# Two-layer transformer with differential attention, gated convolution and product-key experts

A Trainium2 kernel in raw Bass, and a series of changes to it. Each change is traced through the code, then its result is given.

The kernel runs four windows of 128 tokens, two layers over two token blocks, and each window has 128 expert slots. For each slot the Pool gathers one expert row into a ring, the Vector engine forms its dot product, ScalarE turns that into a gated weight and a diagonal, and TensorE uses the diagonal to accumulate the value half. Most of the other work (projections, attention or convolution, and the top-16 ranking of keys) runs as side steps, each due at a slot number and taken by `along`. Counting semaphores such as `v_used`, `idx_ready`, `best_ready` and `best_exp` order the engines, and the `Pool` class numbers the uses of PSUM bank pairs. `idx` and `gates` hold two windows, so window n overwrites the columns of window n-2.

## The inputs

The reference program's inputs, by name, type and shape:

~~~text
x: float32 [1, 256, 1024]
rel_bias: float32 [32, 8]
norm_mix: float32 [2, 1024]
norm_ffn: float32 [2, 1024]
attn_w_qkv: float32 [1, 1024, 3072]
attn_q_gain: float32 [1, 64]
attn_k_gain: float32 [1, 64]
attn_lam_q1: float32 [1, 64]
attn_lam_k1: float32 [1, 64]
attn_lam_q2: float32 [1, 64]
attn_lam_k2: float32 [1, 64]
attn_sub_gain: float32 [1, 128]
attn_w_o: float32 [1, 1024, 1024]
conv_w_in: float32 [1, 1024, 3072]
conv_w: float32 [1, 3, 1024]
conv_w_out: float32 [1, 1024, 1024]
sgu_w_in: float32 [0, 1024, 2048]
sgu_v_gain: float32 [0, 1024]
sgu_w_s: float32 [0, 8, 128, 128]
sgu_b_s: float32 [0, 8, 128]
sgu_w_out: float32 [0, 1024, 1024]
peer_w_q: float32 [2, 1024, 2048]
peer_keys: float32 [2, 8, 2, 128, 128]
peer_u: float32 [2, 16384, 1024]
peer_v: float32 [2, 16384, 1024]
~~~

## The kernel

This version passes the check below. Parts that the changes do not touch are left out, as marked.

~~~python
import math
from contextlib import ExitStack
import numpy as np
import concourse.bass as bass
from concourse import mybir
F32 = mybir.dt.float32
U32 = mybir.dt.uint32
ALU = mybir.AluOpType
ACT = mybir.ActivationFunctionType
AX = mybir.AxisListType
P = 128
D = 1024
SEQ = 256
DEPTH = 2
KT = D // P
HEADS = 8
DH = 64
BUCKETS = 32
MAX_DIST = 128
PH = 8
TOPK = 16
NKEYS = 128
EXPERTS = NKEYS * NKEYS
SLOTS = PH * TOPK
RING = 8
SPLIT = 2
WINDOWS = DEPTH * (SEQ // P)
ALL = WINDOWS * SLOTS
CHUNK = 512
EPS = 1e-6
LAM_INIT = 0.8 - 0.6 * math.exp(-0.3 * 0)
LOW = -3.0e38
MASKED = -1.0e30
def bucket_of_distance():
# ... lines 35 to 37 left out
    nf = np.maximum(n, 1).astype(np.float32)
    large = exact + (np.log(nf / exact) / math.log(MAX_DIST / exact) * (BUCKETS - exact)).astype(np.int32)
    row = np.where(n < exact, n, np.minimum(large, BUCKETS - 1))
    return np.where(dist < 0, BUCKETS, row)
CONSTS = {}
for _name, _size in (("ident", P), ("iota", TOPK), ("gain_mix", DEPTH * KT), ("gain_ffn", DEPTH * KT), ("qk_gain", 2),
                     ("sub_gain", 1), ("taps", 3 * KT), ("lam", 4 * DH)):
    CONSTS[_name] = (sum(size for _, size in CONSTS.values()), _size)
CONST_COLUMNS = sum(size for _, size in CONSTS.values())
def steady_of(n):
    start = (n - 1) * SLOTS
    return {name: start + at for name, at in AT[n].items()}
AT = (
    {},
    dict(q0=12, k0=28, q1=31, k1=58,
         logits0=30, bias0=31, max0=35, exp0=36, diff0=40, turn0=43, values0=47,
         logits1=60, bias1=61, max1=65, exp1=66, diff1=71, turn1=74, values1=78,
         norm0=58, norm1=80, gain=54, y0=62, y1=86, out00=72, out10=83, out01=88, out11=92, h0=92, f0=94, h1=96, f1=98, scale=97,
         wq0=98, wq1=106, wq2=114, wq3=122),
    dict(x=2, in2=6, in4=16, in3=26, in5=36, in0=46, in1=56, z0=25, z1=45, turn_z0=27, turn_z1=47, turn_g0=57, turn_g1=67,
         conv0=38, conv1=50, gain=67, times0=60, times1=69, out00=70, out10=75, out01=79, out11=83, h0=83, f0=85, h1=87, f1=89,
         scale=88, wq0=92, wq1=106, wq2=161, wq3=188),
    dict(x=2, in3=6, in5=15, in2=24, in4=42, in0=51, in1=69, z0=51, z1=25, turn_z0=53, turn_z1=27, turn_g0=62, turn_g1=80,
         conv0=61, conv1=31, gain=80, times0=68, times1=82, out00=77, out10=82, out01=87, out11=91, h0=91, f0=93, h1=95, f1=97,
         scale=96, wq0=98, wq1=108, wq2=132, wq3=156),
)
SECOND_HEAD = 0
FIRST_NORM = 8
LATE_RANK_PROJECT = {1: 0, 2: 34, 3: 59}
QUERY_ORDER = {1: (2, 3, 1, 0)}
RANK_AT = {(0, 3): 75, (1, 2): 133, (1, 3): 149}
HALF = KT // 2
RANK_PIECES = {(0, 1): 1.5, (0, 2): 1.5, (0, 3): 1.25, (1, 0): 2, (2, 0): 1.25, (2, 2): 1.15, (2, 3): 1.15, (3, 0): 1.5}
LATE_IN_PROJECT = {2: 9, 1: 17, 5: 26, 3: 43}
LATE_NORM = {2: 24, 1: 27, 3: 54}
SHARED = {(1, "in", 0), (1, "in", 4), (1, "in", 5), (1, "out", 0), (1, "wq", 0), (1, "wq", 1),
          (3, "in", 1), (3, "in", 2), (3, "in", 3), (3, "in", 5), (3, "out", 0), (3, "out", 1), (3, "wq", 1), (3, "wq", 2), (3, "wq", 3)}
PARTS = 2
DEEP = KT // PARTS
WARM = 3
def chunk_of(n, what, c):
    return QUERY_ORDER[n][c] if what == "wq" and n in QUERY_ORDER else c
def pieces(n, c):
    return RANK_PIECES.get((n, c), 1)
def ranked_at(n, c):
    if (n, c) in RANK_AT:
        return RANK_AT[n, c]
    return 13 + (steady_of(n)[f"wq{c}"] if n else LATE_RANK_PROJECT[c])
def gates_from(n, c):
    return int(15 / pieces(n, c)) + 1
class Pool:
    def __init__(self, banks, written, read):
        self.banks, self.written, self.read = banks, written, read
        self.number = {}
    def begin(self, key):
        self.number[key] = len(self.number)
    def bank(self, key):
        return self.banks[self.number[key] % 2]
    def read_sem(self, key):
        return self.read[self.number[key] % 2]
    def written_sem(self, key):
        return self.written[self.number[key] % 2]
    def times(self, key):
        return self.number[key] // 2
def along(sides, slot):
    for side in sides:
        while side["due"] is not None and side["due"] <= slot:
            side["due"] = next(side["steps"], None)
def begun(*steps):
    return [{"steps": s, "due": 0} for s in steps]
def build(nc, consts, x_rows, x_cols, bias_rows, ffn_rows, w_qkv, w_o, conv_w_in, conv_w_out, peer_w_q, peer_keys, peer_uv, out):
    with ExitStack() as ctx:
        def sb(name, shape, dt=F32):
            return ctx.enter_context(nc.sbuf_tensor(name, shape, dt))
        def psum(name):
            return ctx.enter_context(nc.psum_tensor(name, [P, 512], F32))
        def sem(name):
            return ctx.enter_context(nc.semaphore(name))
# ... lines 116 to 120 left out
        def of_const(name):
            at, size = CONSTS[name]
            return const[:, at:at + size]
# ... lines 124 to 126 left out
        lam4 = of_const("lam").rearrange("p (i d) -> p i d", i=4)
        ring = sb("ring", [P, RING, 2 * D])
        stream = sb("stream", [P, KT * CHUNK])
        kept = sb("kept", [P, 2, KT * CHUNK])
# ... lines 131 to 141 left out
        attn = scratch[:, 0:D].rearrange("p (i k) -> p i k", i=4)
        aT = scratch[:, D:2 * D].rearrange("p (b i q) -> p b i q", b=2, i=4)
        zT = kT[:, 0:KT * (P + 2)].rearrange("p (c t) -> p c t", c=KT)
        kTh = kT[:, 0:HEADS * SEQ].rearrange("p (b h t) -> p b h t", b=2, h=HEADS)
        qT = sb("qT", [P, 4, P])
        keysT = sb("keysT", [P, 2 * PH, NKEYS])
        score = sb("score", [P, 2, 4, NKEYS])
        pick = sb("pick", [P, 4 * TOPK, TOPK])
        cand = pick[:, 0:2 * TOPK, :].rearrange("p (j a) c -> p j a c", j=2)
        top = sb("top", [P, PH, TOPK])
        top_i = sb("top_i", [P, PH, TOPK], U32)
        top_f = sb("top_f", [P, PH, TOPK])
        kept_slice = sb("kept_slice", [P, CHUNK])
        best = sb("best", [P, PH, TOPK])
        best_e = sb("best_e", [P, 2, TOPK])
        best_s = sb("best_s", [P, 2])
        pos = sb("pos", [P, 2, TOPK], U32)
        pos2 = sb("pos2", [P, 2, 2, TOPK], U32)
        pos_f = sb("pos_f", [P, 2, 2, TOPK])
        row_f = sb("row_f", [P, 2, 2, TOPK])
        idx_f = sb("idx_f", [P, 2, TOPK])
        idx = sb("idx", [P, 2 * SLOTS], U32)
        gates = sb("gates", [P, 2 * SLOTS])
        idx_last = sb("idx_last", [P, 2, SPLIT], U32)
        stat = sb("stat", [P, 8])
        total = sb("total", [P, 1])
        root = sb("root", [P, 8])
        root_t = sb("root_t", [P, 8])
        scale_mix = sb("scale_mix", [P, WINDOWS])
        scale_ffn = sb("scale_ffn", [P, WINDOWS])
        mx = sb("mx", [P, 2, 8])
        sums = sb("sums", [P, 2, 8])
        lam_s = sb("lam_s", [P, 2])
        neg_lam = sb("neg_lam", [P, 1])
        gains = sb("gains", [P, 2])
        dots = sb("dots", [P, RING])
        gelu = sb("gelu", [P, RING])
        weight = sb("weight", [P, RING])
        diag = sb("diag", [P, RING, P])
        acc = [psum("acc0"), psum("acc1")]
        def pool_of(name, banks=None):
            return Pool(banks or [psum(f"{name}0"), psum(f"{name}1")], [sem(f"{name}_written{i}") for i in range(2)],
                        [sem(f"{name}_read{i}") for i in range(2)])
# ... lines 185 to 208 left out
        gains_made = sem("gains_made")
        lam_sum = sem("lam_sum")
        lam_exp = sem("lam_exp")
        q_normed = sem("q_normed")
        k_normed = sem("k_normed")
        logit_max = sem("logit_max")
        exps = sem("exps")
        attn_ready = sem("attn_ready")
        y_ready = sem("y_ready")
        yT_ready = sem("yT_ready")
        z_ready = sem("z_ready")
        score_used = sem("score_used")
        idx_ready = sem("idx_ready")
        best_ready = sem("best_ready")
        best_exp = sem("best_exp")
        uv_in = [sem(f"uv_in{i}") for i in range(RING)]
        v_last_in = [sem(f"v_last_in{i}") for i in range(SPLIT)]
        dot_done = sem("dot_done")
        gelu_done = sem("gelu_done")
        weight_ready = sem("weight_ready")
        diag_ready = sem("diag_ready")
        v_used = sem("v_used")
        acc_read = sem("acc_read")
        out_done = sem("out_done")
        dve_step = sem("dve_step")
        out_dram = out.rearrange("a (b p) d -> (a b) p d", p=P)
        uv_dram = peer_uv.rearrange("l e d -> (l e) d")
        half_dram = peer_uv.rearrange("l e (s d) -> (l e s) d", s=2)
        in_dram = [w_qkv[0], conv_w_in[0]]
        out_w_dram = [w_o[0], conv_w_out[0]]
        STREAM = 0
        places = {STREAM: stream[:, :], 6: spare[:, :], 7: kept[:, 0, :], 8: kept[:, 1, :], 9: kept_work, 10: ring[:, 6:8, :].rearrange("p r d -> p (r d)")}
        HOLES, SLICES = 11, 12
# ... lines 242 to 244 left out
        slices = [(rows1[:, CHUNK:4 * CHUNK], 0, 3), (kT[:, KT * (P + 2):KT * (P + 2) + 2 * CHUNK], 3, 2), (rows[:, CHUNK:2 * CHUNK], 5, 1),
                  (kept_slice[:, :], 6, 1), (score[:, 1, :, :].rearrange("p j k -> p (j k)"), 7, 1)]
        scattered = {place: [part[:, i * CHUNK:(i + 1) * CHUNK] for part, _, count in parts for i in range(count)]
                     for place, parts in ((HOLES, holes), (SLICES, slices))}
        for i in range(4):
# ... lines 250 to 260 left out
        FIRST_ROWS, LATER_ROWS = (2, 3, 6, 7, 4, 5, 0, 1), (2, 3, 4, 5, 0, 1)
        row_of = [FIRST_ROWS[s % RING] if s < SLOTS else LATER_ROWS[(s - SLOTS) % len(LATER_ROWS)] for s in range(ALL)]
        row_before = [max((r for r in range(s) if row_of[r] == row_of[s]), default=None) for s in range(ALL)]
        row_count = [row_of[:s + 1].count(row_of[s]) for s in range(ALL)]
        def ring_at(s):
            return row_of[s]
        def slot(s):
            return ring[:, row_of[s], :], uv_in[row_of[s]], 16 * row_count[s]
        def in_order(n):
            return sorted(range(6), key=lambda c: AT[n][f"in{c}"])
        def gated_order(n):
            return sorted(range(2), key=lambda c: AT[n][f"z{c}"])
        def gated_count(n, c):
            return 2 * (n - 2) + gated_order(n).index(c) + 1
        def values_pool(n):
            return ss if n else ff
# ... lines 277 to 282 left out
        def score_of(n, c):
            return score[:, c % 2 if n < 2 else 0, :, :]
        def mixed_rows(n, c):
            if n == 0:
                return rows[:, c * CHUNK:(c + 1) * CHUNK] if c < 3 else rows1[:, 0:CHUNK]
            return rows1[:, c * CHUNK:(c + 1) * CHUNK]
        def held(n, what, c):
            if (n, what, c) in SHARED:
                return held_at[n - 1, what, chunk_of(n, what, c)]
            return held_at[n, what, c]
        def reader_after(n, what, c):
            return next(((n + 1, what, later) for later in range(6) if (n + 1, what, later) in SHARED and chunk_of(n + 1, what, later) == c), None)
# ... lines 295 to 299 left out
        def copied(eng, pool, *keys):
            for key in keys:
                eng.wait_ge(pool.read_sem(key), pool.times(key) + 1)
        def written(eng, pool, key):
            eng.wait_ge(pool.written_sem(key), pool.times(key) + 1)
        block = ctx.enter_context(nc.Block())
        @block.tensor
        def _(pe):
# ... lines 308 to 312 left out
            def wait_weights(n, what, c, k):
# ... lines 314 to 328 left out
                elif k == 0:
                    pe.wait_ge(w_in[place], 16 * (before + 1))
            def project_part(pool, n, what, c, src, ks, columns=slice(0, CHUNK), part=""):
                width = columns.stop - columns.start
                key = (n, what + part, c)
# ... lines 334 to 343 left out
            def project(pool, n, what, c, src, at, ks=range(KT)):
                for i, k in enumerate(ks):
                    yield at + i
                    project_part(pool, n, what, c, src, (k,))
# ... lines 348 to 352 left out
            def tiles(src, first, count=4):
                return [src[:, (first + j) * P:(first + j + 1) * P] for j in range(count)]
            def turn_qk(n, what, c):
                pe.wait_ge(q_normed if what == "q" else k_normed, 2 * n + c + 1)
                transpose4((n, what, c), tiles(mixed_rows(n, c if what == "q" else 2 + c), 0))
# ... lines 358 to 367 left out
            def turn_attention(n, c, kb):
                pe.wait_ge(attn_ready, 2 * n + c + 1)
                transpose4((n, "attn", 2 * c + kb), [attn[:, i, kb * P:(kb + 1) * P] for i in range(4)])
# ... lines 371 to 381 left out
            def turn_y(n, c):
                pe.wait_ge(y_ready, 2 * n + c + 1)
                transpose4((n, "y", c), tiles(rows, 4 * c))
            def turn_h(n, what, c):
# ... lines 386 to 389 left out
                transpose4((n, what, c), tiles(h[:, n % 2, :], 4 * c))
            def turn_queries(n, c, part="", js=range(2)):
                copied(pe, pp, (n, "wq" + part, c))
                transpose4((n, "qt" + part, c), tiles(query_rows(n, c), 2 * js[0], 2 * len(js)))
            def score_keys(n, c, part="", js=range(2)):
                pe.wait_ge(keys_in, 16 * (n // 2 + 1))
                copied(pe, tt, (n, "qt" + part, c))
# ... lines 397 to 489 left out
            def late(c):
                yield from rank(0, c, LATE_RANK_PROJECT[c])
            def late_input(c):
                yield from project(pp, 1, "in", c, xT1, LATE_IN_PROJECT[c])
            def turn_late(what, c):
                yield steady_of(1)[f"{what}{c}"]
                turn_qk(1, what, c)
# ... lines 497 to 508 left out
            def turn_mixed(c):
                yield steady_of(1)[f"y{c}"]
                turn_y(1, c)
# ... lines 512 to 526 left out
            def experts(n, c):
                yield from rank(n, c, steady_of(n)[f"wq{c}"])
            def gated_input(n):
                at = steady_of(n)
                for c in range(2):
                    yield at["x"] + c
                    turn_h(n, "x", c)
                for i, c in enumerate(in_order(n)):
                    for half in range(2):
                        yield at[f"in{c}"] + HALF * half
                        if i == 0:
                            copied(pe, tt, (n, "x", half))
                        yield from project(pp, n, "in", c, xTm[n % 2], at[f"in{c}"] + HALF * half, range(HALF * half, HALF * (half + 1)))
# ... lines 540 to 578 left out
        def _(sp):
            def matrix_of(n, what, c):
                return {"in": in_dram[n // 2], "out": out_w_dram[n // 2], "wq": peer_w_q[n // 2]}[what][chunk_of(n, what, c)]
            def last_reader(n, what, c):
                if reader_after(n, what, c):
                    return reader_after(n, what, c)
                return n, "wqb" if (n, what, c) == (0, "wq", 0) else what, c
# ... lines 586 to 597 left out
            def load_stream(n, what, c, before, previous):
                size = DEEP * CHUNK
                for part in range(PARTS):
                    if previous is not None and part < PARTS - 1:
                        sp.wait_ge(part_used, (PARTS - 1) * (before - 1) + part + 1)
                    elif previous is not None:
                        written(sp, pp, last_reader(*previous))
                    sp.dma_start(stream[:, part * size:(part + 1) * size],
                                 matrix_of(n, what, c)[:, part * size:(part + 1) * size]).then_inc(part_in[part], 16)
            def load_holes(parts, columns):
                for part, k, count in parts:
                    sp.dma_start(part, columns[:, k * CHUNK:(k + count) * CHUNK]).then_inc(holes_in, 16)
            def load_slices(columns):
                sp.wait_ge(score_used, 8)
                written(sp, tt, (1, "qt", 3))
                for part, k, count in slices:
                    sp.dma_start(part, columns[:, k * CHUNK:(k + count) * CHUNK]).then_inc(slices_in, 16)
            load_first()
            previous = {}
# ... lines 617 to 633 left out
                    sp.dma_start(places[place], matrix_of(n, what, c)).then_inc(w_in[place], 16)
                if (n, what, c) == (0, "wq", 1):
                    written(sp, pp, (0, "out", 1))
                    load_holes(holes[0:2], matrix_of(1, "in", 2))
                previous[place] = n, what, c
            for b in range(2):
                for c in range(2 - b):
                    sp.wait_ge(h_finished, 2 * (2 + b) + c + 1)
                    sp.dma_start(out_dram[b][:, c * CHUNK:(c + 1) * CHUNK], h[:, b, c * CHUNK:(c + 1) * CHUNK]).then_inc(out_done, 16)
            sp.wait_ge(out_done, 64)
        @block.gpsimd
        def _(pool):
            pool.wait_ge(const_in, 16)
            pool.wait_ge(x_cols_in[1], 16)
            nc.gpsimd.tensor_tensor(xT1, xT1, gain_mix[:, 0:KT].unsqueeze(2).to_broadcast([P, KT, P]), ALU.mult).then_inc(x1_scaled, 1)
            for n in range(WINDOWS):
                for k in range(SLOTS):
                    s = n * SLOTS + k
                    if s < 2:
                        pool.wait_ge(idx_ready, s + 1)
                    elif s == TOPK // 2:
                        pool.wait_ge(idx_ready, 3)
                    elif k % TOPK == 0:
                        pool.wait_ge(idx_ready, s // TOPK + 3)
                    if s < RING:
                        if ring_at(s) < 2:
                            written(pool, ff, (1, "in", 4))
                        elif ring_at(s) < 4:
                            written(pool, pp, (0, "in", 3))
                        elif ring_at(s) < 6:
                            written(pool, ff, (1, "in", 0))
                        else:
                            written(pool, pp, (0, "wqb", 0))
                    else:
                        pool.wait_ge(v_used, row_before[s] + 1)
                    dst, landed, _ = slot(s)
                    at = s % (2 * SLOTS)
                    if s < ALL - SPLIT:
                        nc.gpsimd.indirect_dma_start(dst, None, uv_dram, bass.IndirectOffsetOnAxis(idx[:, at:at + 1], 0)).then_inc(landed, 16)
                    else:
                        last = s - ALL + SPLIT
                        nc.gpsimd.indirect_dma_start(dst[:, 0:D], None, half_dram, bass.IndirectOffsetOnAxis(idx_last[:, 0, last:last + 1], 0)).then_inc(landed, 16)
            for s in range(ALL - SPLIT, ALL):
                dst, _, _ = slot(s)
                last = s - ALL + SPLIT
                nc.gpsimd.indirect_dma_start(dst[:, D:], None, half_dram, bass.IndirectOffsetOnAxis(idx_last[:, 1, last:last + 1], 0)).then_inc(v_last_in[s - ALL], 16)
        @block.scalar
        def _(act):
            def copy(pool, key, dst, scale=1.0):
                written(act, pool, key)
                width = 1
                for size in dst.shape[1:]:
                    width *= size
                src = pool.bank(key)[:, 0:width]
                if len(dst.shape) == 3:
                    src = src.rearrange("p (a c) -> p a c", a=dst.shape[1])
                nc.scalar.activation(dst, src, ACT.Copy, scale=scale).then_inc(pool.read_sem(key), 1)
            def copy_scaled(key, dst, columns):
                written(act, tt, key)
                for j in range(4):
                    ins = nc.scalar.activation(dst[:, j, :], tt.bank(key)[:, j * P:(j + 1) * P], ACT.Copy, scale=columns[:, j:j + 1])
                    if j < 3 and key[0:2] == (0, "f"):
                        ins.then_inc(f_column_copied, 1)
                ins.then_inc(tt.read_sem(key), 1)
# ... lines 698 to 716 left out
            def copy_attention(n, c, kb):
                copy(tt, (n, "attn", 2 * c + kb), aT[:, kb, :, :])
            def copy_values(n, c):
                copy(values_pool(n), (n, "values", c), rows[:, c * CHUNK:(c + 1) * CHUNK])
            def copy_y(n, c):
                copy(tt, (n, "y", c), yT[:, 4 * c:4 * c + 4, :], gains[:, 1:2])
            def copy_f(n, c):
# ... lines 724 to 726 left out
                copy_scaled((n, "f", c), xT[:, 4 * c:4 * c + 4, :], gain_ffn[:, first:first + 4])
            def copy_queries(n, c, part="", js=range(2)):
                act.wait_ge(ffn_scaled, n + 1)
                dst = query_rows(n, c)[:, 256 * js[0]:256 * js[0] + 256 * len(js)]
                copy(pp, (n, "wq" + part, c), dst, scale_ffn[:, n:n + 1])
            def copy_turned(n, c, part="", js=range(2)):
                copy(tt, (n, "qt" + part, c), qT[:, 2 * js[0]:2 * js[0] + 2 * len(js), :])
            def copy_scores(n, c, part="", js=range(2)):
                if n > 1:
                    act.wait_ge(score_used, 4 * n + c)
                elif 4 * n + c >= 2:
                    act.wait_ge(score_used, 4 * n + c - 1)
                key = (n, "score" + part, c)
                written(act, ss, key)
                first, last = 2 * js[0], 2 * js[0] + 2 * len(js)
                src = ss.bank(key)[:, first * P:last * P].rearrange("p (a c) -> p a c", c=P)
                nc.scalar.activation(score_of(n, c)[:, first:last, :], src, ACT.Copy).then_inc(ss.read_sem(key), 1)
            def exponential_gates(n, c, js=range(2)):
                act.wait_ge(best_ready, PH * n + 2 * c + js[-1] + 1)
                nc.scalar.activation(best_e[:, js[0]:js[-1] + 1, :], best_e[:, js[0]:js[-1] + 1, :], ACT.Exp).then_inc(best_exp, len(js))
            def front():
                act.dma_start(const[:, :], consts).then_inc(const_in, 16)
# ... lines 749 to 781 left out
                copy_turned(0, 0, "a", range(0, 1))
                copy_scores(0, 0, "a", range(0, 1))
                copy_queries(0, 0, "b", range(1, 2))
                copy_turned(0, 0, "b", range(1, 2))
                copy_in(ff, 1, 0)
                copy_scores(0, 0, "b", range(1, 2))
                exponential_gates(0, 0, range(0, 1))
                copy_in(ff, 1, 4)
            def rank(n, c, at):
                yield at + 8
                copy_queries(n, c)
                yield at + 10
                copy_turned(n, c)
                yield at + 12
                copy_scores(n, c)
                yield ranked_at(n, c) + gates_from(n, c)
                exponential_gates(n, c)
            def second_head():
                yield SECOND_HEAD + 6
                exponential_gates(0, 0, range(1, 2))
            def late(c):
                yield from rank(0, c, LATE_RANK_PROJECT[c])
            def late_input(c):
                yield LATE_IN_PROJECT[c] + 8
                copy_in(pp, 1, c)
            def turn_late(what, c):
                yield steady_of(1)[f"{what}{c}"] + 1
                copy_qk(1, what, c)
            def attention(c):
                at = steady_of(1)
                for half in range(2):
                    yield at[f"exp{c}"] + 2 * half
# ... lines 814 to 819 left out
            def turn_mixed(c):
                yield steady_of(1)[f"y{c}"] + 1
                copy_y(1, c)
# ... lines 823 to 835 left out
            def new_keys():
                yield steady_of(1)["wq3"] + 14
                written(act, ss, (1, "score", 3))
                act.dma_start(keysT[:, :, :].rearrange("p a k -> p (a k)"), peer_keys[1]).then_inc(keys_in, 16)
            def experts(n, c):
                yield from rank(n, c, steady_of(n)[f"wq{c}"])
            def gated_input(n):
                at = steady_of(n)
                for c in range(2):
                    yield at["x"] + c + 1
                    if c == 0:
                        act.wait_ge(dot_done, SLOTS * (n - 1))
                    first = n // 2 * KT + 4 * c
                    copy_scaled((n, "x", c), xTm[n % 2][:, 4 * c:4 * c + 4, :], gain_mix[:, first:first + 4])
                first, second = gated_order(n)
                turned = {2 + first: (n - 1, "g", 1), 2 + second: (n, "z", first), 0: (n, "z", second), 1: (n, "g", 0)}
                for c in in_order(n):
                    if c >= 4:
                        continue
                    yield at[f"in{c}"] + 8
                    if (n, c) != (2, 2):
                        written(act, tt, turned[c])
                    copy_in(pp, n, c)
# ... lines 859 to 863 left out
            def weigh(s):
# ... lines 865 to 868 left out
                act.wait_ge(gelu_done, s + 1)
                nc.scalar.activation(weight[:, r:r + 1], gelu[:, r:r + 1], ACT.Copy, scale=gates[:, at:at + 1]).then_inc(weight_ready, 1)
                act.wait_ge(weight_ready, s + 1)
                if s >= RING:
                    act.wait_ge(v_used, s - RING + 1)
                nc.scalar.activation(diag[:, r, :], ident, ACT.Copy, scale=weight[:, r:r + 1]).then_inc(diag_ready, 1)
            front()
            sides = begun(second_head(), late(1), late_input(2), turn_late("q", 0), late_input(1), turn_late("k", 0), attention(0),
# ... lines 877 to 886 left out
        def _(dve):
            done = [0]
            def link(ins):
                done[0] += 1
                ins.then_inc(dve_step, 1)
                dve.wait_ge(dve_step, done[0])
            def whole(steps):
                for _ in steps:
                    pass
# ... lines 896 to 913 left out
            def sum_squares(b, squares=qTa[:, :, :].rearrange("p k t -> p (k t)")):
                link(nc.vector.tensor_tensor_reduce(squares, h[:, b, :], h[:, b, :], 1.0, 0.0, ALU.mult, ALU.add, total[:, :]))
# ... lines 916 to 928 left out
            def scale_columns(dst, first, last):
                gain = gain_mix[:, first:last].unsqueeze(2).to_broadcast([P, last - first, P])
                link(nc.vector.tensor_tensor(dst[:, first:last, :], dst[:, first:last, :], gain, ALU.mult))
                dve.sem_inc(x_scaled, 1)
# ... lines 933 to 941 left out
            def prepare_lambda():
                dve.wait_ge(lam_exp, 1)
                link(nc.vector.tensor_tensor(neg_lam[:, :], lam_s[:, 1:2], lam_s[:, 0:1], ALU.subtract))
                link(nc.vector.tensor_scalar(neg_lam[:, :], neg_lam[:, :], -LAM_INIT, None, ALU.add))
# ... lines 946 to 1033 left out
            def top16(values, tops, indices):
# ... lines 1035 to 1040 left out
                yield from top8(values, [t[:, 8:16] for t in tops], [i[:, 8:16] for i in indices])
            def ranked(n, c, part="", js=range(2)):
                copied(dve, ss, (n, "score" + part, c))
                j0, j1 = js[0], js[-1] + 1
                first, last = 4 * (c % 2) + 2 * j0, 4 * (c % 2) + 2 * j1
                yield from top16([score_of(n, c)[:, j, :] for j in range(2 * j0, 2 * j1)], [top[:, k, :] for k in range(first, last)],
                                 [top_i[:, k, :] for k in range(first, last)])
                if j1 == 2:
                    dve.sem_inc(score_used, 1)
                yield
                link(nc.vector.tensor_copy(top_f[:, first:last, :], top_i[:, first:last, :]))
                halves = top[:, first:last, :].rearrange("p (j s) k -> p j s k", s=2)
                shape = [P, j1 - j0, TOPK, TOPK]
                link(nc.vector.tensor_tensor(cand[:, j0:j1, :, :], halves[:, :, 0, :].unsqueeze(3).to_broadcast(shape),
                                             halves[:, :, 1, :].unsqueeze(2).to_broadcast(shape), ALU.add))
                yield
                flat = [cand[:, j, :, :].rearrange("p a c -> p (a c)") for j in js]
                yield from top16(flat, [best[:, 2 * c + j, :] for j in js], [pos[:, j, :] for j in js])
                yield
                link(nc.vector.tensor_scalar(pos2[:, j0:j1, 0, :], pos[:, j0:j1, :], 4, None, ALU.logical_shift_right))
                link(nc.vector.tensor_scalar(pos2[:, j0:j1, 1, :], pos[:, j0:j1, :], TOPK - 1, None, ALU.bitwise_and))
                link(nc.vector.tensor_copy(pos_f[:, j0:j1, :, :], pos2[:, j0:j1, :, :]))
                yield
                picked = pos_f[:, j0:j1, :, :].rearrange("p j s k -> p (j s k)")
                hot = pick[:, 2 * TOPK * j0:2 * TOPK * j1, :]
                shape = [P, 2 * TOPK * (j1 - j0), TOPK]
                link(nc.vector.tensor_tensor(hot, picked.unsqueeze(2).to_broadcast(shape), iota.unsqueeze(1).to_broadcast(shape), ALU.is_equal))
                yield
                by_half = hot.rearrange("p (h k) a -> p h k a", k=TOPK)
                link(nc.vector.tensor_tensor(by_half, by_half, top_f[:, first:last, :].unsqueeze(2).to_broadcast([P, 2 * (j1 - j0), TOPK, TOPK]),
                                             ALU.mult))
                yield
                link(nc.vector.tensor_reduce(row_f[:, j0:j1, :, :].rearrange("p j s k -> p (j s k)"), hot, AX.X, ALU.add))
                yield
                link(nc.vector.scalar_tensor_tensor(out=idx_f[:, j0:j1, :], in0=row_f[:, j0:j1, 0, :], scalar=float(NKEYS), in1=row_f[:, j0:j1, 1, :],
                                                    op0=ALU.mult, op1=ALU.add))
                at = n % 2 * SLOTS + (2 * c + j0) * TOPK
                size = (j1 - j0) * TOPK
                link(nc.vector.tensor_scalar(idx[:, at:at + size], idx_f[:, j0:j1, :].rearrange("p j k -> p (j k)"),
                                             float(n // 2 * EXPERTS), None, ALU.add))
                if (n, c) == (WINDOWS - 1, 3):
                    for half in range(2):
                        link(nc.vector.tensor_scalar(idx_last[:, half, :], idx_f[:, 1, TOPK - SPLIT:TOPK], 2.0, float(2 * (n // 2) * EXPERTS + half),
                                                     ALU.mult, ALU.add))
                dve.sem_inc(idx_ready, j1 - j0)
                pair = best[:, 2 * c + j0:2 * c + j1, :]
                link(nc.vector.tensor_tensor(best_e[:, j0:j1, :], pair, pair[:, :, 0:1].to_broadcast([P, j1 - j0, TOPK]), ALU.subtract))
                dve.sem_inc(best_ready, j1 - j0)
            def first_head():
                half = TOPK // 2
# ... lines 1091 to 1115 left out
                first_indices(half, TOPK, 4)
                link(nc.vector.tensor_tensor(best_e[:, 0, :], best[:, 0, :], best[:, 0, 0:1].to_broadcast([P, TOPK]), ALU.subtract))
                dve.sem_inc(best_ready, 1)
            def first_indices(first, last, bits):
                span = 1 << bits
# ... lines 1121 to 1126 left out
                hot = pick[:, 32:48, 0:span].rearrange("p (h k) a -> p h k a", h=2)
                link(nc.vector.tensor_tensor(hot, pos_f[:, 0, :, 0:count].unsqueeze(3).to_broadcast(shape),
                                             iota[:, 0:span].unsqueeze(1).unsqueeze(1).to_broadcast(shape), ALU.is_equal))
                link(nc.vector.tensor_tensor(hot, hot, top_f[:, 0:2, 0:span].unsqueeze(2).to_broadcast(shape), ALU.mult))
                link(nc.vector.tensor_reduce(row_f[:, 0, :, 0:count], hot, AX.X, ALU.add))
                link(nc.vector.scalar_tensor_tensor(out=idx_f[:, 0, 0:count], in0=row_f[:, 0, 0, 0:count], scalar=float(NKEYS),
                                                    in1=row_f[:, 0, 1, 0:count], op0=ALU.mult, op1=ALU.add))
                later = max(first, 1)
                link(nc.vector.tensor_copy(idx[:, later:last], idx_f[:, 0, later - first:count]))
                dve.sem_inc(idx_ready, 1)
            def gate_values(n, c, js=range(2)):
                j0, j1 = js[0], js[-1] + 1
                at = n % 2 * SLOTS + (2 * c + j0) * TOPK
                size = (j1 - j0) * TOPK
                dve.wait_ge(best_exp, PH * n + 2 * c + j1)
                link(nc.vector.tensor_reduce(best_s[:, j0:j1], best_e[:, j0:j1, :], AX.X, ALU.add))
                link(nc.vector.reciprocal(best_s[:, j0:j1], best_s[:, j0:j1]))
                g3 = gates[:, at:at + size].rearrange("p (h k) -> p h k", k=TOPK)
                link(nc.vector.tensor_tensor(g3, best_e[:, j0:j1, :], best_s[:, j0:j1].unsqueeze(2).to_broadcast([P, j1 - j0, TOPK]), ALU.mult))
            def paced(steps, at, per_slot):
                for i, _ in enumerate(steps):
                    if int((i + 1) / per_slot) > int(i / per_slot):
                        yield at + int((i + 1) / per_slot)
            def front():
                link(nc.vector.memset(diag[:, 0:4, :], 0.0))
                dve.sem_inc(warm_ready, 1)
                dve.wait_ge(const_in, 16)
                dve.wait_ge(x_first_in, 16)
                scale_columns(xT, 0, 4)
                dve.wait_ge(x_cols_in[0], 16)
                scale_columns(xT, 4, KT)
# ... lines 1158 to 1181 left out
                expert_rows(0)
                first_head()
                gate_values(0, 0, range(0, 1))
            def first_norm():
                yield FIRST_NORM
                yield from paced(norm_qk(ff, 1, 0), FIRST_NORM, 1)
            def second_head():
                yield SECOND_HEAD
                yield from paced(ranked(0, 0, "b", range(1, 2)), SECOND_HEAD, 3)
                yield SECOND_HEAD + 7
                gate_values(0, 0, range(1, 2))
            def late(c):
                at = ranked_at(0, c)
                yield at
                yield from paced(ranked(0, c), at, pieces(0, c))
                yield at + gates_from(0, c) + 1
                gate_values(0, c)
            def late_input(c):
                at = LATE_NORM[c]
                yield at
                yield from paced(norm_qk(pp, 1, c), at, 1)
            def attention(c):
                at = steady_of(1)
                for i in range(4):
                    yield at[f"bias{c}"] + i
                    add_bias(1, 4 * c + i)
                yield at[f"max{c}"]
                negative_max(1, c)
                yield at[f"diff{c}"]
                yield from paced(difference(1, c), at[f"diff{c}"], 1)
                yield at[f"norm{c}"]
                yield from paced(norm_values(1, c), at[f"norm{c}"], 1)
            def output(n):
                at = steady_of(n)
                for c in range(2):
                    yield at[f"h{c}"]
                    add_output(n, c)
                yield at["scale"]
                yield from paced(scale_for_experts(n), at["scale"], 1)
                yield at["scale"] + 3
                expert_rows(n)
            def experts(n, c):
                at = ranked_at(n, c)
                yield at
                yield from paced(ranked(n, c), at, pieces(n, c))
                yield at + gates_from(n, c) + 1
                gate_values(n, c)
            def gated_input(n):
                at = steady_of(n)
                yield at["x"] + 4
                yield from paced(scale_for_mixer(n), at["x"] + 4, 1)
                yield at["x"] + 7
                if n == 2:
                    link(nc.vector.memset(zT[:, :, 0:2], 0.0))
                else:
                    link(nc.vector.tensor_copy(zT[:, :, 0:2], zT[:, :, P:P + 2]))
                for c in gated_order(n):
                    yield at[f"z{c}"]
                    copied(dve, pp, (n, "in", 2 + c))
                    key = (n, "in", 4 + c)
                    written(dve, pp, key)
                    part = rows[:, 0:CHUNK]
                    link(nc.vector.scalar_tensor_tensor(out=part, in0=pp.bank(key)[:, :], scalar=scale_mix[:, n:n + 1], in1=part,
                                                        op0=ALU.mult, op1=ALU.mult))
                    dve.sem_inc(pp.read_sem(key), 1)
                    dve.sem_inc(z_ready, 1)
            def convolve(n):
# ... lines 1249 to 1262 left out
                for c in range(2):
                    yield at[f"times{c}"]
                    key = (n, "g", c)
                    written(dve, tt, key)
                    part = yT[:, 4 * c:4 * c + 4, :]
                    link(nc.vector.tensor_tensor(part, part, tt.bank(key)[:, :].rearrange("p (k t) -> p k t", t=P), ALU.mult))
                    dve.sem_inc(tt.read_sem(key), 1)
                    dve.sem_inc(yT_ready, 1)
            def finish(n):
                b = n % 2
                yield SLOTS * (n + 1)
                if n == WINDOWS - 1:
                    dve.wait_ge(v_first_used, 1)
                else:
                    dve.wait_ge(v_used, SLOTS * (n + 1))
                for c in range(2):
                    if n == WINDOWS - 1 and c == 1:
                        dve.wait_ge(v_used, ALL)
                    hh = h[:, b, c * CHUNK:(c + 1) * CHUNK]
# ... lines 1282 to 1284 left out
            def dot(s):
                row, landed, count = slot(s)
                dve.wait_ge(landed, count)
                nc.vector.tensor_tensor_reduce(row[:, 0:D], row[:, 0:D], xf[:, s // SLOTS % 2, :], 1.0, 0.0, ALU.mult, ALU.add,
                                               dots[:, s % RING:s % RING + 1]).then_inc(dot_done, 1)
            front()
            sides = begun(*(finish(n) for n in range(WINDOWS - 1)))
            sides += begun(second_head(), first_norm(), late_input(2), late(1), late_input(1), attention(0), late(2), late_input(3), late(3), attention(1),
                           output(1), *(experts(1, c) for c in range(4)))
# ... lines 1294 to 1299 left out
def in_chunks(matrix):
    layers, _, columns = matrix.shape
    return matrix.reshape(layers, KT, P, columns // CHUNK, CHUNK).transpose(0, 3, 2, 1, 4).reshape(
        layers, columns // CHUNK, P, KT * CHUNK)
def in_columns(rows):
    return rows.reshape(-1, rows.shape[-1] // P, P).transpose(2, 0, 1).reshape(P, -1)
def laid_out(inputs):
# ... lines 1307 to 1309 left out
    parts = dict(ident=np.eye(P, dtype=np.float32), iota=np.tile(np.arange(TOPK, dtype=np.float32), (P, 1)),
# ... lines 1311 to 1313 left out
                 lam=np.tile(np.concatenate([inputs[f"attn_lam_{name}"][0] for name in ("q1", "k1", "q2", "k2")]), (P, 1)))
# ... lines 1315 to 1322 left out
def kernel(**inputs):
# ... lines 1324 to 1327 left out
    for name, a in laid_out({name: np.asarray(a) for name, a in inputs.items()}).items():
        a = np.ascontiguousarray(a)
        arrays[f"in_{name}_dram"] = a
        args.append(nc.dram_tensor(f"in_{name}_dram", a.shape, mybir.dt.from_np(a.dtype), kind="ExternalInput").ap())
    out = nc.dram_tensor("out_0_dram", (1, SEQ, D), F32, kind="ExternalOutput").ap()
# ... lines 1333 to 1336 left out
~~~

## The check

Each version is built for the chip and then run in the instruction-level simulator with its race detector on. The run must end, and the outputs must be finite and agree with the reference within bounds. A version can fail by a data race (a PSUM bank conflict among them), a semaphore race, a deadlock, NaN or inf, wrong values, a read of memory that it has not written, or a refusal by the build. The simulator fills memory that was never written with NaN and refuses most reads of bytes that still belong to an earlier tile.

## Change 1, to the kernel above

~~~diff
--- before.py
+++ after.py
@@ -67,7 +67,7 @@
 QUERY_ORDER = {1: (2, 3, 1, 0)}
 RANK_AT = {(0, 3): 75, (1, 2): 133, (1, 3): 149}
 HALF = KT // 2
-RANK_PIECES = {(0, 1): 1.5, (0, 2): 1.5, (0, 3): 1.25, (1, 0): 2, (2, 0): 1.25, (2, 2): 1.15, (2, 3): 1.15, (3, 0): 1.5}
+RANK_PIECES = {(0, 1): 1.5, (0, 2): 1.5, (0, 3): 1.25, (1, 0): 2, (2, 0): 1.25, (2, 2): 1.25, (2, 3): 1.15, (3, 0): 1.5}
 LATE_IN_PROJECT = {2: 9, 1: 17, 5: 26, 3: 43}
 LATE_NORM = {2: 24, 1: 27, 3: 54}
 SHARED = {(1, "in", 0), (1, "in", 4), (1, "in", 5), (1, "out", 0), (1, "wq", 0), (1, "wq", 1),
@@ -85,6 +85,11 @@
     return 13 + (steady_of(n)[f"wq{c}"] if n else LATE_RANK_PROJECT[c])
 def gates_from(n, c):
     return int(15 / pieces(n, c)) + 1
+def powers_at(n, c):
+    at = ranked_at(n, c) + gates_from(n, c)
+    return at + (RING - 1 if at < SLOTS else 5)
+def gates_at(n, c):
+    return ranked_at(n, c) + gates_from(n, c) + 4
 class Pool:
     def __init__(self, banks, written, read):
         self.banks, self.written, self.read = banks, written, read
@@ -154,6 +159,7 @@
         kept_slice = sb("kept_slice", [P, CHUNK])
         best = sb("best", [P, PH, TOPK])
         best_e = sb("best_e", [P, 2, TOPK])
+        euler = sb("euler", [P, TOPK])
         best_s = sb("best_s", [P, 2])
         pos = sb("pos", [P, 2, TOPK], U32)
         pos2 = sb("pos2", [P, 2, 2, TOPK], U32)
@@ -221,6 +227,7 @@
         idx_ready = sem("idx_ready")
         best_ready = sem("best_ready")
         best_exp = sem("best_exp")
+        euler_set = sem("euler_set")
         uv_in = [sem(f"uv_in{i}") for i in range(RING)]
         v_last_in = [sem(f"v_last_in{i}") for i in range(SPLIT)]
         dot_done = sem("dot_done")
@@ -646,6 +653,14 @@
             pool.wait_ge(const_in, 16)
             pool.wait_ge(x_cols_in[1], 16)
             nc.gpsimd.tensor_tensor(xT1, xT1, gain_mix[:, 0:KT].unsqueeze(2).to_broadcast([P, KT, P]), ALU.mult).then_inc(x1_scaled, 1)
+            nc.gpsimd.memset(euler[:, :], math.e).then_inc(euler_set, 1)
+            pool.wait_ge(euler_set, 1)
+            def powers(n, c):
+                for j in range(2):
+                    yield powers_at(n, c) + j
+                    pool.wait_ge(best_ready, PH * n + 2 * c + 2)
+                    nc.gpsimd.tensor_tensor(best_e[:, j, :], euler[:, :], best_e[:, j, :], ALU.pow).then_inc(best_exp, 1)
+            sides = begun(*(powers(n, c) for n in range(WINDOWS) for c in range(4) if n or c))
             for n in range(WINDOWS):
                 for k in range(SLOTS):
                     s = n * SLOTS + k
@@ -673,6 +688,7 @@
                     else:
                         last = s - ALL + SPLIT
                         nc.gpsimd.indirect_dma_start(dst[:, 0:D], None, half_dram, bass.IndirectOffsetOnAxis(idx_last[:, 0, last:last + 1], 0)).then_inc(landed, 16)
+                    along(sides, s)
             for s in range(ALL - SPLIT, ALL):
                 dst, _, _ = slot(s)
                 last = s - ALL + SPLIT
@@ -794,8 +810,6 @@
                 copy_turned(n, c)
                 yield at + 12
                 copy_scores(n, c)
-                yield ranked_at(n, c) + gates_from(n, c)
-                exponential_gates(n, c)
             def second_head():
                 yield SECOND_HEAD + 6
                 exponential_gates(0, 0, range(1, 2))
@@ -1194,7 +1208,7 @@
                 at = ranked_at(0, c)
                 yield at
                 yield from paced(ranked(0, c), at, pieces(0, c))
-                yield at + gates_from(0, c) + 1
+                yield gates_at(0, c)
                 gate_values(0, c)
             def late_input(c):
                 at = LATE_NORM[c]
@@ -1224,7 +1238,7 @@
                 at = ranked_at(n, c)
                 yield at
                 yield from paced(ranked(n, c), at, pieces(n, c))
-                yield at + gates_from(n, c) + 1
+                yield gates_at(n, c)
                 gate_values(n, c)
             def gated_input(n):
                 at = steady_of(n)
~~~

The change moves most gate exponentials from ScalarE's `Exp` to GPSIMD `pow` instructions between the expert gathers, runs `gate_values` later, and spaces `ranked(2, 2)` more tightly. Two things are to be checked: whether each slice of `gates` is rewritten only between `weigh`'s reads for window n-2 and those for window n, and whether the waits on `best_ready`, `best_exp` and `v_used` never form a cycle.

`gate_values(2, 2)` writes columns 64 to 95 of `gates` after `best_exp` 22. With a = `ranked_at` + `gates_from` = 302 + 13 = 315, the second `pow` follows gather 321, which waited for `v_used` 316. `weigh` waits for its own `weight_ready` before it makes the diagonal TensorE uses, so the reads of slots 64 to 95 are complete. For (3, 3), a = 441 and `v_used` 442 covers slots 224 to 255.

The new values come in time too. `gates_at` is 319 for slot 320, 62 for slot 64 and 382 for slot 384; every other one is at least four slots early. `link` waits for each write before the later `dot` is issued.

The Pool waits on `best_ready` after gather a+5, or a+7 where a is below 128. `gates_from` ends `ranked` by slot a, so the Vector engine needs only rows already gathered. `gate_values`, at slot a+4, needs the `pow` behind gather a+6 or a+8, which needs `v_used` a+1. `dot(a)` precedes slot a+4, so every wait points to an earlier slot and no cycle closes.

Verdict: it passes the check.

Result: the version passed the check.

## Change 2, on top of change 1

~~~diff
--- before.py
+++ after.py
@@ -56,7 +56,7 @@
          wq0=98, wq1=106, wq2=114, wq3=122),
     dict(x=2, in2=6, in4=16, in3=26, in5=36, in0=46, in1=56, z0=25, z1=45, turn_z0=27, turn_z1=47, turn_g0=57, turn_g1=67,
          conv0=38, conv1=50, gain=67, times0=60, times1=69, out00=70, out10=75, out01=79, out11=83, h0=83, f0=85, h1=87, f1=89,
-         scale=88, wq0=92, wq1=106, wq2=161, wq3=188),
+         scale=88, wq0=92, wq1=106, wq2=160, wq3=188),
     dict(x=2, in3=6, in5=15, in2=24, in4=42, in0=51, in1=69, z0=51, z1=25, turn_z0=53, turn_z1=27, turn_g0=62, turn_g1=80,
          conv0=61, conv1=31, gain=80, times0=68, times1=82, out00=77, out10=82, out01=87, out11=91, h0=91, f0=93, h1=95, f1=97,
          scale=96, wq0=98, wq1=108, wq2=132, wq3=156),
@@ -67,7 +67,7 @@
 QUERY_ORDER = {1: (2, 3, 1, 0)}
 RANK_AT = {(0, 3): 75, (1, 2): 133, (1, 3): 149}
 HALF = KT // 2
-RANK_PIECES = {(0, 1): 1.5, (0, 2): 1.5, (0, 3): 1.25, (1, 0): 2, (2, 0): 1.25, (2, 2): 1.25, (2, 3): 1.15, (3, 0): 1.5}
+RANK_PIECES = {(0, 1): 1.5, (0, 2): 1.5, (0, 3): 1.25, (1, 0): 2, (2, 0): 1.25, (2, 2): 1.15, (2, 3): 1.15, (3, 0): 1.5}
 LATE_IN_PROJECT = {2: 9, 1: 17, 5: 26, 3: 43}
 LATE_NORM = {2: 24, 1: 27, 3: 54}
 SHARED = {(1, "in", 0), (1, "in", 4), (1, "in", 5), (1, "out", 0), (1, "wq", 0), (1, "wq", 1),
@@ -1153,6 +1153,8 @@
                 at = n % 2 * SLOTS + (2 * c + j0) * TOPK
                 size = (j1 - j0) * TOPK
                 dve.wait_ge(best_exp, PH * n + 2 * c + j1)
+                if n >= 2:
+                    dve.wait_ge(weight_ready, (n - 2) * SLOTS + (2 * c + j1) * TOPK)
                 link(nc.vector.tensor_reduce(best_s[:, j0:j1], best_e[:, j0:j1, :], AX.X, ALU.add))
                 link(nc.vector.reciprocal(best_s[:, j0:j1], best_s[:, j0:j1]))
                 g3 = gates[:, at:at + size].rearrange("p (h k) -> p h k", k=TOPK)
~~~

The change starts the `wq2` step of window 2 one slot earlier, returns its `RANK_PIECES` entry to 1.15, and makes `gate_values` wait on `weight_ready` from window 2 on. Two things are to be checked: whether all engines still take the `pp`, `tt` and `ss` banks in one order around that slot, and whether `gate_values(2, 2)` is issued before the `dot` whose `weigh` first reads those `gates`.

Step `wq2` of window 2 now starts at slot 128 + 160 = 288. Window 3 counts from 256: its `in2` runs over slots 280 to 287 and its `in4` starts at 298. On `pp` the sequence stays in2, wq2, in4. ScalarE copies in2 at 288 and the queries at 296, the same order. On `tt`, `copy_turned` at 298 lies between `turn_z1` at 283 and `turn_z0` at 309. On `ss`, the score copy at 300 lies between those of (2, 1) at 246 and (2, 3) at 328. No other start lies between the old slot and the new one, so every bank keeps its number and its reader.

`ranked_at(2, 2)` is 301 and `gates_from` is int(15 / 1.15) + 1 = 14, so `gates_at` is 301 + 14 + 4 = 319. The step precedes `dot(320)`, whose `weigh` is the first to read the new column 64. Its new wait asks `weight_ready` for (4 + 2) * 16 = 96. The `best_exp` wait before it already passed through gather 321 and `v_used` 316, so that count stands and nothing blocks.

Verdict: it passes the check.

Result: the version passed the check.

## Change 3, on top of change 2

~~~diff
--- before.py
+++ after.py
@@ -67,7 +67,7 @@
 QUERY_ORDER = {1: (2, 3, 1, 0)}
 RANK_AT = {(0, 3): 75, (1, 2): 133, (1, 3): 149}
 HALF = KT // 2
-RANK_PIECES = {(0, 1): 1.5, (0, 2): 1.5, (0, 3): 1.25, (1, 0): 2, (2, 0): 1.25, (2, 2): 1.15, (2, 3): 1.15, (3, 0): 1.5}
+RANK_PIECES = {(0, 1): 1.5, (0, 2): 1.5, (0, 3): 1.25, (1, 0): 2, (2, 0): 1.25, (2, 2): 1.25, (2, 3): 1.15, (3, 0): 1.5}
 LATE_IN_PROJECT = {2: 9, 1: 17, 5: 26, 3: 43}
 LATE_NORM = {2: 24, 1: 27, 3: 54}
 SHARED = {(1, "in", 0), (1, "in", 4), (1, "in", 5), (1, "out", 0), (1, "wq", 0), (1, "wq", 1),
@@ -89,7 +89,7 @@
     at = ranked_at(n, c) + gates_from(n, c)
     return at + (RING - 1 if at < SLOTS else 5)
 def gates_at(n, c):
-    return ranked_at(n, c) + gates_from(n, c) + 4
+    return ranked_at(n, c) + gates_from(n, c) + 5
 class Pool:
     def __init__(self, banks, written, read):
         self.banks, self.written, self.read = banks, written, read
@@ -159,7 +159,7 @@
         kept_slice = sb("kept_slice", [P, CHUNK])
         best = sb("best", [P, PH, TOPK])
         best_e = sb("best_e", [P, 2, TOPK])
-        euler = sb("euler", [P, TOPK])
+        euler = sb("euler", [P, TOPK // 2])
         best_s = sb("best_s", [P, 2])
         pos = sb("pos", [P, 2, TOPK], U32)
         pos2 = sb("pos2", [P, 2, 2, TOPK], U32)
@@ -656,10 +656,14 @@
             nc.gpsimd.memset(euler[:, :], math.e).then_inc(euler_set, 1)
             pool.wait_ge(euler_set, 1)
             def powers(n, c):
-                for j in range(2):
-                    yield powers_at(n, c) + j
+                half = TOPK // 2
+                for i in range(4):
+                    yield powers_at(n, c) + i
                     pool.wait_ge(best_ready, PH * n + 2 * c + 2)
-                    nc.gpsimd.tensor_tensor(best_e[:, j, :], euler[:, :], best_e[:, j, :], ALU.pow).then_inc(best_exp, 1)
+                    part = best_e[:, i // 2, i % 2 * half:(i % 2 + 1) * half]
+                    raised = nc.gpsimd.tensor_tensor(part, euler[:, :], part, ALU.pow)
+                    if i % 2:
+                        raised.then_inc(best_exp, 1)
             sides = begun(*(powers(n, c) for n in range(WINDOWS) for c in range(4) if n or c))
             for n in range(WINDOWS):
                 for k in range(SLOTS):
~~~

The change halves `euler`, splits each head's `pow` into two Pool instructions over four slots, sets `gates_at` one slot later, and sets the (2, 2) entry of `RANK_PIECES` to 1.25. Two things are to be checked: whether `best_exp`, incremented only by each second half, covers both halves of `best_e`, and whether every `gate_values` is issued before the `dot` whose `weigh` first reads its `gates`.

Each head's `pow` is now two Pool instructions over columns 0 to 7 and 8 to 15 of `best_e`, and only the second increments `best_exp`. The Trainium skill's "GPSIMD Engine Reference" states that each core finishes its own 16 partitions of one instruction before starting the next, and that an instruction completes only when all eight cores have landed their writes. Completion of the second half thus covers the first. The total stays one increment per head, matching `PH * n + 2 * c + j1`.

For (2, 2), `ranked_at` is 301 and `gates_from` 13, so `gates_at` is 301 + 13 + 5 = 319, ahead of slot 320. The other tight ones are (0, 2) at 63 for slot 64 and (3, 0) at 383 for slot 384; the rest are at least three slots early. The last half follows gather 322, which waits for `v_used` 317. `gate_values` waits for it at slot 319, when `dot(316)` is already issued. In general the count needed is a+3 against a step at a+5, so the later pieces close no cycle.

Verdict: it passes the check.

Result: the version passed the check.

## Change 4, on top of change 2

~~~diff
--- before.py
+++ after.py
@@ -56,7 +56,7 @@
          wq0=98, wq1=106, wq2=114, wq3=122),
     dict(x=2, in2=6, in4=16, in3=26, in5=36, in0=46, in1=56, z0=25, z1=45, turn_z0=27, turn_z1=47, turn_g0=57, turn_g1=67,
          conv0=38, conv1=50, gain=67, times0=60, times1=69, out00=70, out10=75, out01=79, out11=83, h0=83, f0=85, h1=87, f1=89,
-         scale=88, wq0=92, wq1=106, wq2=160, wq3=188),
+         scale=88, wq0=92, wq1=106, wq2=161, wq3=188),
     dict(x=2, in3=6, in5=15, in2=24, in4=42, in0=51, in1=69, z0=51, z1=25, turn_z0=53, turn_z1=27, turn_g0=62, turn_g1=80,
          conv0=61, conv1=31, gain=80, times0=68, times1=82, out00=77, out10=82, out01=87, out11=91, h0=91, f0=93, h1=95, f1=97,
          scale=96, wq0=98, wq1=108, wq2=132, wq3=156),
@@ -89,7 +89,7 @@
     at = ranked_at(n, c) + gates_from(n, c)
     return at + (RING - 1 if at < SLOTS else 5)
 def gates_at(n, c):
-    return ranked_at(n, c) + gates_from(n, c) + 4
+    return ranked_at(n, c) + gates_from(n, c) + 5
 class Pool:
     def __init__(self, banks, written, read):
         self.banks, self.written, self.read = banks, written, read
@@ -159,7 +159,7 @@
         kept_slice = sb("kept_slice", [P, CHUNK])
         best = sb("best", [P, PH, TOPK])
         best_e = sb("best_e", [P, 2, TOPK])
-        euler = sb("euler", [P, TOPK])
+        euler = sb("euler", [P, TOPK // 2])
         best_s = sb("best_s", [P, 2])
         pos = sb("pos", [P, 2, TOPK], U32)
         pos2 = sb("pos2", [P, 2, 2, TOPK], U32)
@@ -656,10 +656,14 @@
             nc.gpsimd.memset(euler[:, :], math.e).then_inc(euler_set, 1)
             pool.wait_ge(euler_set, 1)
             def powers(n, c):
-                for j in range(2):
-                    yield powers_at(n, c) + j
+                half = TOPK // 2
+                for i in range(4):
+                    yield powers_at(n, c) + i
                     pool.wait_ge(best_ready, PH * n + 2 * c + 2)
-                    nc.gpsimd.tensor_tensor(best_e[:, j, :], euler[:, :], best_e[:, j, :], ALU.pow).then_inc(best_exp, 1)
+                    part = best_e[:, i // 2, i % 2 * half:(i % 2 + 1) * half]
+                    raised = nc.gpsimd.tensor_tensor(part, euler[:, :], part, ALU.pow)
+                    if i % 2:
+                        raised.then_inc(best_exp, 1)
             sides = begun(*(powers(n, c) for n in range(WINDOWS) for c in range(4) if n or c))
             for n in range(WINDOWS):
                 for k in range(SLOTS):
~~~

The change halves `euler`, splits each head's `pow` into two Pool instructions over four slots, and moves `gates_at` and the `wq2` step of window 2 one slot later each. Two things are to be checked: whether `gate_values(2, 2)` writes `gates` before `weigh(320)` reads them, and whether the increment of `best_exp` on each second half also covers the first half's write to `best_e`.

Step `wq2` starts at 128 + 161 = 289, so `ranked_at(2, 2)` is 302, `gates_from` is 14 and `gates_at` is 302 + 14 + 5 = 321. A step due at slot S follows `dot(S-1)`: `finish(n)`, due at `SLOTS * (n + 1)`, waits for the use of the slot before. `gate_values(2, 2)` therefore follows `dot(320)` on the Vector queue.

Slot 320 is the first of window 2 to use `gates` column 64, and `weigh(320)` waits for `gelu_done` 321, which `dot(320)` lets through. The write's `best_exp` 22 comes from the half issued after gather 324, and that gather waited for `v_used` 319, covering `weigh` only through slot 318. Its `weight_ready` count of 96 covers only window 0. Nothing orders the write of columns 64 to 95 against `weigh(320)`, which can take window 0's gate.

The second halves are sound. The Trainium skill's "GPSIMD Engine Reference" has each core finish its share of one instruction before the next, and completion needs all eight cores. `best_e` is whole when counted, but `gates` is written in a race with its reader.

Verdict: it fails with a data race.

Result: the version failed with a data race.

~~~text
RaceCondition: Single-core race (core 0)
WRITE(gates) without proper synchronization with prior op READ(gates) which is Activation instruction #1128, but this WRITE is only synchronized with Activation instructions through #1123.
Prior Instruction I-7545 : ACT Activation wait:S[gelu_done]>=321 out=[dt.float32@weight_set:[[8, 128], [1, 1]]] in=[dt.float32@gelu_set:[[8, 128], [1, 1]], 0, dt.float32@gates_set+64:[[256, 128], [1, 1]], 0] func=ActivationFunctionType.Copy  update:S[weight_ready]++1
Current Instruction I-11242 : DVE TensorTensor wait:S[dve_step]>=583 out=[dt.float32@gates_set+64:[[256, 128], [1, 32]]] in=[dt.float32@best_e_set:[[32, 128], [1, 32]], dt.float32@best_s_set:[[2, 128], [1, 2], [0, 16]]] op=AluOpType.mult  update:S[dve_step]++1
~~~
